# A change to a kernel

A Trainium2 kernel in Tile. Each change is traced through the code before it is run; then its result is given, and at the end why.

## The reference

~~~python
import jax, jax.numpy as jnp
from jax import lax
import numpy as np
D_MODEL = 1024
BATCH = 1
SEQ = 2048
DEPTH = 2
D_MIX = D_MODEL
GLA_HEADS = 4
GLA_DK = 64
GLA_DV = 128
GLA_WIDTH = GLA_HEADS * GLA_DV
GLA_KEY_WIDTH = GLA_HEADS * GLA_DK
GLA_GATE_RANK = 16
GLA_GATE_TEMP = 16.0
GLA_CHUNK = 64
MLA_HEADS = 4
MLA_NOPE = 128
MLA_ROPE = 64
MLA_QK = MLA_NOPE + MLA_ROPE
MLA_DV = 128
MLA_WIDTH = MLA_HEADS * MLA_DV
MLA_Q_RANK = 256
MLA_KV_RANK = 128
ROPE_THETA = 10000.0
Q_BLOCK = 128
EPS = 1e-6
IN_SPLITS = (GLA_KEY_WIDTH, GLA_KEY_WIDTH, GLA_WIDTH, GLA_GATE_RANK, GLA_WIDTH,
             MLA_Q_RANK, MLA_KV_RANK, MLA_ROPE, MLA_WIDTH)
D_IN = sum(IN_SPLITS)
kernel_name = "hymba_gla_mla_hybrid_trunk"
def rmsnorm(t, g):
    t32 = t.astype(jnp.float32)
    y = t32 * lax.rsqrt(jnp.mean(t32 * t32, axis=-1, keepdims=True) + EPS)
    return (y * g.astype(jnp.float32)).astype(t.dtype)
def apply_rope(t, cos, sin):
    half = t.shape[-1] // 2
    t32 = t.astype(jnp.float32)
    t1, t2 = t32[..., :half], t32[..., half:]
    return jnp.concatenate([t1 * cos - t2 * sin, t1 * sin + t2 * cos], axis=-1).astype(t.dtype)
def gla_mix(q, k, v, log_a, norm_g):
    B, S = q.shape[0], q.shape[1]
    n_chunks = S // GLA_CHUNK
    def to_chunks(t):
        return t.astype(jnp.float32).reshape(B, n_chunks, GLA_CHUNK, GLA_HEADS, -1).transpose(0, 3, 1, 2, 4)
    qc = to_chunks(q) * (GLA_DK ** -0.5)
    kc, vc, lac = to_chunks(k), to_chunks(v), to_chunks(log_a)
    b = jnp.cumsum(lac, axis=3)
    b_last = b[:, :, :, -1:, :]
    q_dec = qc * jnp.exp(b)
    k_inv = kc * jnp.exp(-b)
    k_end = kc * jnp.exp(b_last - b)
    causal = jnp.tril(jnp.ones((GLA_CHUNK, GLA_CHUNK), dtype=bool))
    a_intra = jnp.where(causal, jnp.einsum('bhnik,bhnjk->bhnij', q_dec, k_inv), 0.0)
    o_intra = jnp.einsum('bhnij,bhnjv->bhniv', a_intra, vc)
    chunk_update = jnp.einsum('bhnjk,bhnjv->bhnkv', k_end, vc)
    chunk_decay = jnp.exp(b_last[:, :, :, 0, :])
    def step(state, inp):
        decay, upd = inp
        return decay[..., None] * state + upd, state
    state0 = jnp.zeros((B, GLA_HEADS, GLA_DK, GLA_DV), jnp.float32)
    _, state_prev = lax.scan(step, state0,
                             (jnp.moveaxis(chunk_decay, 2, 0), jnp.moveaxis(chunk_update, 2, 0)))
    state_prev = jnp.moveaxis(state_prev, 0, 2)
    o_inter = jnp.einsum('bhnik,bhnkv->bhniv', q_dec, state_prev)
    o = (o_intra + o_inter).transpose(0, 2, 3, 1, 4).reshape(B, S, GLA_HEADS, GLA_DV)
    o = rmsnorm(o.astype(q.dtype), norm_g)
    return o.reshape(B, S, GLA_WIDTH)
def block_causal_attention(q, k, v):
    B, S = q.shape[0], q.shape[1]
    n_blocks = S // Q_BLOCK
    scale = MLA_QK ** -0.5
    kt = k.transpose(0, 2, 1, 3)
    vt = v.transpose(0, 2, 1, 3)
    qb = q.transpose(0, 2, 1, 3).reshape(B, MLA_HEADS, n_blocks, Q_BLOCK, MLA_QK).transpose(2, 0, 1, 3, 4)
    key_idx = jnp.arange(S)
    def one_block(args):
        q_blk, i = args
        s = jnp.einsum('bhqd,bhkd->bhqk', q_blk, kt).astype(jnp.float32) * scale
        q_idx = i * Q_BLOCK + jnp.arange(Q_BLOCK)
        s = jnp.where(key_idx[None, :] <= q_idx[:, None], s, -jnp.inf)
        p = jax.nn.softmax(s, axis=-1).astype(v.dtype)
        return jnp.einsum('bhqk,bhkd->bhqd', p, vt)
    o = lax.map(one_block, (qb, jnp.arange(n_blocks)))
    return o.transpose(1, 0, 3, 2, 4).reshape(B, S, MLA_HEADS * MLA_DV)
def setup_inputs(seed: int = 0) -> dict:
    key = jax.random.key(seed)
    ks = jax.random.split(key, 16)
    f32 = jnp.float32
    def w(k, shape, fan_in):
        return jax.random.normal(k, shape, f32) * (fan_in ** -0.5)
    def gain(k, shape):
        return 1.0 + 0.02 * jax.random.normal(k, shape, f32)
    x = jax.random.normal(ks[0], (BATCH, SEQ, D_MODEL), f32)
    offsets = jax.random.randint(ks[1], (BATCH, 1), 0, 1024, dtype=jnp.int32)
    positions = offsets + jnp.arange(SEQ, dtype=jnp.int32)[None, :]
    return {
        "x": x,
        "positions": positions,
        "norm_g": gain(ks[2], (DEPTH, D_MODEL)),
        "w_in": w(ks[3], (DEPTH, D_MODEL, D_IN), D_MODEL),
        "w_gla_gate_up": w(ks[4], (DEPTH, GLA_GATE_RANK, GLA_KEY_WIDTH), GLA_GATE_RANK),
        "b_gla_gate": 0.01 * jax.random.normal(ks[5], (DEPTH, GLA_KEY_WIDTH), f32),
        "gla_norm_g": gain(ks[6], (DEPTH, GLA_DV)),
        "mla_q_norm_g": gain(ks[7], (DEPTH, MLA_Q_RANK)),
        "w_uq": w(ks[8], (DEPTH, MLA_Q_RANK, MLA_HEADS * MLA_QK), MLA_Q_RANK),
        "mla_kv_norm_g": gain(ks[9], (DEPTH, MLA_KV_RANK)),
        "w_ukv": w(ks[10], (DEPTH, MLA_KV_RANK, MLA_HEADS * (MLA_NOPE + MLA_DV)), MLA_KV_RANK),
        "q_head_g": gain(ks[11], (DEPTH, MLA_QK)),
        "k_head_g": gain(ks[12], (DEPTH, MLA_QK)),
        "w_out": w(ks[13], (DEPTH, D_MIX, D_MODEL), D_MIX),
    }
def reference(x, positions, norm_g, w_in, w_gla_gate_up, b_gla_gate, gla_norm_g,
              mla_q_norm_g, w_uq, mla_kv_norm_g, w_ukv, q_head_g, k_head_g, w_out):
    B, S = x.shape[0], x.shape[1]
    split_idx = [int(v) for v in np.cumsum(IN_SPLITS)[:-1]]
    inv_freq = ROPE_THETA ** (-jnp.arange(0, MLA_ROPE, 2, dtype=jnp.float32) / MLA_ROPE)
    ang = positions.astype(jnp.float32)[..., None] * inv_freq
    cos = jnp.cos(ang)[:, :, None, :]
    sin = jnp.sin(ang)[:, :, None, :]
    for l in range(DEPTH):
        h = rmsnorm(x, norm_g[l])
        z = h @ w_in[l]
        (g_q, g_k, g_v, g_lr, g_gate,
         c_q, c_kv, k_pe, m_gate) = jnp.split(z, split_idx, axis=-1)
        gate_logit = (g_lr @ w_gla_gate_up[l] + b_gla_gate[l]).astype(jnp.float32)
        log_a = jax.nn.log_sigmoid(gate_logit) / GLA_GATE_TEMP
        o_gla = gla_mix(g_q.reshape(B, S, GLA_HEADS, GLA_DK),
                        g_k.reshape(B, S, GLA_HEADS, GLA_DK),
                        g_v.reshape(B, S, GLA_HEADS, GLA_DV),
                        log_a.reshape(B, S, GLA_HEADS, GLA_DK),
                        gla_norm_g[l])
        o_gla = o_gla * jax.nn.silu(g_gate)
        q = (rmsnorm(c_q, mla_q_norm_g[l]) @ w_uq[l]).reshape(B, S, MLA_HEADS, MLA_QK)
        kv = (rmsnorm(c_kv, mla_kv_norm_g[l]) @ w_ukv[l]).reshape(B, S, MLA_HEADS, MLA_NOPE + MLA_DV)
        k_nope, v = kv[..., :MLA_NOPE], kv[..., MLA_NOPE:]
        k_rope = jnp.broadcast_to(k_pe[:, :, None, :], (B, S, MLA_HEADS, MLA_ROPE))
        k = jnp.concatenate([k_nope, k_rope], axis=-1)
        q = rmsnorm(q, q_head_g[l])
        k = rmsnorm(k, k_head_g[l])
        q = jnp.concatenate([q[..., :MLA_NOPE], apply_rope(q[..., MLA_NOPE:], cos, sin)], axis=-1)
        k = jnp.concatenate([k[..., :MLA_NOPE], apply_rope(k[..., MLA_NOPE:], cos, sin)], axis=-1)
        o_mla = block_causal_attention(q, k, v) * jax.nn.silu(m_gate)
        x = x + jnp.concatenate([o_gla, o_mla], axis=-1) @ w_out[l]
    return x
_drawn_inputs = setup_inputs
def setup_inputs(seed=0):
    import zlib
    import numpy as np
    out = dict(_drawn_inputs(seed))
    spreads = {}
    factors = {'b_gla_gate': 8.0,
     'gla_norm_g': 4.583,
     'mla_q_norm_g': 8.0,
     'mla_kv_norm_g': 8.0,
     'q_head_g': 8.0,
     'k_head_g': 8.0}
    for name, (base, spread) in spreads.items():
        noise = np.random.default_rng([zlib.crc32(name.encode()), seed]).standard_normal(out[name].shape)
        drawn = base * np.exp(spread * noise) if base else spread * noise
        out[name] = __import__('jax').numpy.asarray(drawn.astype(out[name].dtype))
    for name, factor in factors.items():
        out[name] = (out[name] * factor).astype(out[name].dtype)
    return out
~~~

## The kernel

This version passes the check below. Parts that the changes do not touch are left out, as marked.

~~~python
import math
from contextlib import ExitStack
import numpy as np
import concourse.bass as bass
import concourse.tile as tile
from concourse import mybir
from concourse._compat import with_exitstack
F32 = mybir.dt.float32
F32R = mybir.dt.float32r
I32 = mybir.dt.int32
AF = mybir.ActivationFunctionType
ALU = mybir.AluOpType
AX = mybir.AxisListType
PSUM = bass.MemoryType.PSUM
DRAM = bass.MemoryType.DRAM
MARK = lambda nc, l: None
P = 128
S = 2048
D = 1024
NT = S // P
KT = D // P
DEPTH = 2
HEADS = 4
EPS = 1e-6
NUNITS = 12
QG = 256
NG = S // QG
NTP = 3
NQ = 4
NSTG = 3
WLX = (1, 0, 1)
YPX = 1
REST = 2.5
GST = 3
QPOS = [(0, 1), (0, 2), (0, 3)] + [(p, b) for p in range(1, 6) for b in (1, 3)] + [(6, 1), (6, 2), (6, 3)]
PRE = (1, 3, 5, 6)
PACE = [(2.4, 0.203, 1.9, 10.2, 3, 10),
        (2.1, 0.227, 5.8, 4.0, 3, 4)]
PEO = {mybir.EngineType.PE}
BOOT = {mybir.EngineType.PE, mybir.EngineType.Activation, mybir.EngineType.DVE}
C_ID, C_MASK, C_GM, C_TRI, C_IND, C_IF = 0, 128, 256, 384, 512, 514
C_TOT = 546
@with_exitstack
def trunk(ctx: ExitStack, tc: tile.TileContext, x, positions, norm_g, w_in, w_up, b_up, gla_g,
          mq_g, w_uq, mkv_g, w_ukv, q_g, k_g, w_out, consts, out):
    nc = tc.nc
    V, A, T, G = nc.vector, nc.scalar, nc.tensor, nc.gpsimd
    def dma(o, i):
        nc.sync.dma_start(out=o, in_=i)
    cp = ctx.enter_context(tc.tile_pool(name="cp", bufs=1))
    lp = ctx.enter_context(tc.tile_pool(name="lp", bufs=2))
    up = ctx.enter_context(tc.tile_pool(name="up", bufs=NUNITS))
    dp = ctx.enter_context(tc.tile_pool(name="dp", bufs=1, space=DRAM))
    cst = cp.tile([P, C_TOT], F32, name="cst")
    ident = cst[:, C_ID:C_ID + P]
    mask = cst[:, C_MASK:C_MASK + P]
    gmask = cst[:, C_GM:C_GM + P]
    tri_r = cp.tile([P, P], F32R, name="tri_r")
    ind = cst[:, C_IND:C_IND + 2]
    lat = cp.tile([P, 3, S], F32, name="lat")
    kpe = cp.tile([P, NT, 64], F32, name="kpe")
    cos = cp.tile([P, NT, 32], F32, name="cos")
    sin = cp.tile([P, NT, 32], F32, name="sin")
    nsin = cp.tile([P, NT, 32], F32, name="nsin")
    sspe = cp.tile([P, NT], F32, name="sspe")
    rstd = cp.tile([P, DEPTH, NT], F32, name="rstd")
    xd = [dp.tile([P, D], F32, name=f"xd{t}") for t in range(NT)]
    gd = [dp.tile([P, 512], F32, name=f"gd{t}") for t in range(NT)]
    yd = [dp.tile([P, KT, QG], F32, name=f"yd{g}") for g in range(NG)]
    qd = [dp.tile([P, HEADS, 2, 192], F32, name=f"qd{g}") for g in range(NG)]
    def unit(shape, dt, name):
        return up.tile(shape, dt, tag="u", name=name)
    def tr(o, i):
        k = i.shape[0]
        T.transpose(o, i, ident[:k, :k])
    def mm3(o, lh, ll, rh, rl, start, stop):
        T.matmul(o, lhsT=lh, rhs=rh, start=start, stop=False)
        T.matmul(o, lhsT=lh, rhs=rl, start=False, stop=False)
        T.matmul(o, lhsT=ll, rhs=rh, start=False, stop=stop)
    def rsq(pool, v, n, y, tag):
        l = pool.tile([P, n], F32, tag=tag + "l", name="rl")
        A.activation(out=l, in_=v, func=AF.Ln)
        y0 = pool.tile([P, n], F32, tag=tag + "y", name="ry")
        A.activation(out=y0, in_=l, func=AF.Exp, scale=-0.5)
        q = pool.tile([P, n], F32, tag=tag + "q", name="rq")
        V.tensor_tensor(out=q, in0=y0, in1=y0, op=ALU.mult)
        V.tensor_tensor(out=q, in0=q, in1=v, op=ALU.mult)
        V.tensor_scalar(out=q, in0=q, scalar1=-0.5, scalar2=1.5, op0=ALU.mult, op1=ALU.add)
        V.tensor_tensor(out=y, in0=y0, in1=q, op=ALU.mult)
    def addeps(v):
        V.tensor_scalar(out=v, in0=v, scalar1=EPS, scalar2=None, op0=ALU.add)
    def logsig(pool, z, n, tag, bufs=2, a=None):
        if a is None:
            a = pool.tile([P, n], F32, tag=tag, name="ls_a", bufs=bufs)
        A.activation(out=a, in_=z, func=AF.Abs)
        A.activation(out=a, in_=a, func=AF.Exp, scale=-1.0)
        A.activation(out=a, in_=a, func=AF.Ln, bias=1.0)
        V.scalar_tensor_tensor(out=a, in0=z, scalar=0.0, in1=a, op0=ALU.min, op1=ALU.subtract)
        return a
    def silu(pool, z, tag, a=None):
        a = logsig(pool, z, 512, tag, a=a)
        A.activation(out=a, in_=a, func=AF.Exp)
        V.tensor_tensor(out=a, in0=z, in1=a, op=ALU.mult)
        return a
    hd = [dp.tile([P, KT, P], F32, name=f"hd{t}") for t in range(NT)]
    od = [dp.tile([P, 512], F32, name=f"od{t}") for t in range(NT)]
    tc.keep_in_program_order(A.preload_act_table_set("natural_log_exp_and_others"))
    pos_i = sin.rearrange("p t c -> p (t c)")[0:NT, 0:P].bitcast(I32)
    pos_f = cos.rearrange("p t c -> p (t c)")[0:NT, 0:P]
    def rotary(pool, ps):
        tr(ps[:, 0:NT], pos_f)
        pos = pool.tile([P, NT], F32, name="pos", bufs=1)
        V.tensor_copy(pos, ps[:, 0:NT])
        ang = pool.tile([P, NT, 32], F32, tag="osn", name="ang")
        V.tensor_tensor(out=ang, in0=pos.unsqueeze(2).broadcast_to([P, NT, 32]),
                        in1=cst[:, C_IF:C_IF + 32].unsqueeze(1).broadcast_to([P, NT, 32]), op=ALU.mult)
        kk = pool.tile([P, NT, 32], F32, tag="osn", name="kk")
# ... lines 118 to 139 left out
    def rope(eng, pool, o, i, n, c, s, ns, tag, u=None):
        if u is None:
            u = pool.tile([P, n, 64], F32, tag=tag, name="ropeu", bufs=1)
        c2 = c.unsqueeze(2).broadcast_to([P, n, 2, 32])
        eng.tensor_tensor(out=u.rearrange("p n (a b) -> p n a b", a=2),
                          in0=i.rearrange("p n (a b) -> p n a b", a=2), in1=c2, op=ALU.mult)
        w = pool.tile([P, n, 64], F32, tag=tag + "w", name="ropew", bufs=1)
        eng.tensor_tensor(out=w[:, :, 0:32], in0=i[:, :, 32:64], in1=ns, op=ALU.mult)
        eng.tensor_tensor(out=w[:, :, 32:64], in0=i[:, :, 0:32], in1=s, op=ALU.mult)
        eng.tensor_tensor(out=o, in0=u, in1=w, op=ALU.add)
    def layer_g8(l):
        g8 = lp.tile([P, KT], F32, name="g8")
        dma(g8, norm_g[l].rearrange("(k p) -> p k", p=P))
        smalls[l]["g8"] = g8
    def layer_small(l):
        def sdma(o, i):
            (nc.gpsimd if l == 0 else nc.sync).dma_start(out=o, in_=i)
        r = smalls[l]
        r["glag"] = lp.tile([P, 1], F32, name="glag")
        sdma(r["glag"], gla_g[l].rearrange("(k p) -> p k", p=P))
        r["mqg"] = lp.tile([P, 2], F32, name="mqg")
        sdma(r["mqg"], mq_g[l].rearrange("(k p) -> p k", p=P))
        r["mkvg"] = lp.tile([P, 1], F32, name="mkvg")
        sdma(r["mkvg"], mkv_g[l].rearrange("(k p) -> p k", p=P))
        qk2 = lp.tile([P, 2], F32, name="qk2")
        sdma(qk2[:, 0:1], q_g[l, 0:P].rearrange("(k p) -> p k", p=P))
        sdma(qk2[:, 1:2], k_g[l, 0:P].rearrange("(k p) -> p k", p=P))
        r["gqk"] = lp.tile([P, 1], F32, name="gqk")
        r["gqr"] = lp.tile([P, 64], F32, name="gqr")
        sdma(r["gqr"], q_g[l, P:192].partition_broadcast(P))
        r["gkr"] = lp.tile([P, 64], F32, name="gkr")
        sdma(r["gkr"], k_g[l, P:192].partition_broadcast(P))
        w3 = lp.tile([96, 256], F32, name="w3", bufs=1)
# ... lines 173 to 176 left out
        r["w3"] = lp.tile([96, 256], F32R, name="w3r", bufs=1)
        def finish_w3():
            w = r["w3"]
            tc.keep_in_program_order(A.activation(out=w, in_=w3, func=AF.Copy))
            tc.keep_in_program_order(V.tensor_tensor(out=w[64:96, :], in0=w3[64:96, :], in1=w[64:96, :].bitcast(F32),
                                                     op=ALU.subtract))
        r["finish_w3"] = finish_w3
        def finish():
            sc = 192.0 ** -0.5
            tc.keep_in_program_order(V.tensor_tensor(out=r["gqk"], in0=qk2[:, 0:1], in1=qk2[:, 1:2], op=ALU.mult))
            tc.keep_in_program_order(V.tensor_scalar(out=r["gqk"], in0=r["gqk"], scalar1=sc, scalar2=None, op0=ALU.mult))
            tc.keep_in_program_order(V.tensor_scalar(out=r["gqr"], in0=r["gqr"], scalar1=sc, scalar2=None, op0=ALU.mult))
        r["finish"] = finish
    def wchunk(stage, kk, src, cols, n, name, scale, lo=None, us=None, halves=(0, 1)):
        us, pieces = wpieces(stage, kk, src, cols, n, name, scale, lo, us, halves)
        for load, split in pieces:
            load()
            split()
        return us
    def wpieces(stage, kk, src, cols, n, name, scale, lo=None, us=None, halves=(0, 1)):
# ... lines 197 to 199 left out
        def load(half, k0):
            if k0 == 0:
                for part in "hl":
                    us[part, half] = unit([P, 4, n], F32R, f"{name}_{part}{half}")
            st = sts[half, k0] = stage(half, k0)
            r0 = half * 512 + k0 * P
            for c, c_src, w in cols:
                dma(st[:, :, c:c + w], src[r0:r0 + kk * P, c_src:c_src + w].rearrange("(k p) c -> p k c", p=P))
        def split(half, k0):
            st = sts.pop((half, k0))
            hi, ll = us["h", half][:, k0:k0 + kk, :], us["l", half][:, k0:k0 + kk, :]
            if scale[0] == "rows":
                for k in range(kk):
                    g = scale[1][:, half * 4 + k0 + k:half * 4 + k0 + k + 1]
                    if lo is G and k % 2 == 1:
                        G.tensor_scalar(out=st[:, k, :], in0=st[:, k, :], scalar1=g, scalar2=None, op0=ALU.mult)
                        A.activation(out=hi[:, k, :], in_=st[:, k, :], func=AF.Copy)
                        G.tensor_tensor(out=ll[:, k, :], in0=st[:, k, :], in1=hi[:, k, :].bitcast(F32),
                                        op=ALU.subtract)
                        continue
                    A.activation(out=hi[:, k, :], in_=st[:, k, :], func=AF.Copy, scale=g)
                    V.scalar_tensor_tensor(out=ll[:, k, :], in0=st[:, k, :], scalar=g,
                                           in1=hi[:, k, :].bitcast(F32), op0=ALU.mult, op1=ALU.subtract)
            elif half == 0 and lo is V:
                A.activation(out=hi, in_=st, func=AF.Copy, scale=scale[1])
                V.scalar_tensor_tensor(out=ll, in0=st, scalar=scale[1], in1=hi.bitcast(F32),
                                       op0=ALU.mult, op1=ALU.subtract)
            else:
                if half == 0:
                    A.activation(out=st, in_=st, func=AF.Copy, scale=scale[1])
                A.activation(out=hi, in_=st, func=AF.Copy)
                lo.tensor_tensor(out=ll, in0=st, in1=hi.bitcast(F32), op=ALU.subtract)
        keys = [(half, k0) for half in halves for k0 in range(0, 4, kk)]
        return us, [(lambda i=i: load(*i), lambda i=i: split(*i)) for i in keys]
    def split_small(stage, src, n, g, hi, lo):
        sv = stage()[:, 0:n]
        dma(sv, src)
        A.activation(out=hi, in_=sv, func=AF.Copy, scale=g)
        V.scalar_tensor_tensor(out=lo, in0=sv, scalar=g, in1=hi.bitcast(F32), op0=ALU.mult, op1=ALU.subtract)
    def wk(us, k, n):
        return us["h", k // 4][:, k % 4, 0:n], us["l", k // 4][:, k % 4, 0:n]
    smalls = [{} for _ in range(DEPTH)]
    wi, wo = {}, {}
    COLS = {"mi": ([(0, 1552, 448), (448, 1024, 16)], 464), "qk": ([(0, 0, 512)], 512),
            "v": ([(0, 512, 512)], 512), "gt": ([(0, 1040, 512)], 512), "mg": ([(0, 2000, 512)], 512)}
    def pool_stage(pool, kk, tag="stg", bufs=3):
        return lambda n: (lambda half, k0: pool.tile([P, kk, 512], F32, tag=tag, name="stg", bufs=bufs)[:, :, 0:n])
    def wi_pieces(l, which, stage, kk=2, lo=None):
        cols, n = COLS[which]
        wi[which], pieces = wpieces(stage, kk, w_in[l], cols, n, f"w{which}{l}", ("rows", smalls[l]["g8"]),
                                    lo)
        return pieces
    def load_wi(l, which, wp):
        for load, split in wi_pieces(l, which, pool_stage(wp, 2)(COLS[which][1])):
            load()
            split()
    def boot_stage(which):
        got = {}
        def stage(half, k0):
            if half not in got:
                got[half] = unit([P, 4, COLS[which][1]], F32, f"boot{which}{half}")
            return got[half][:, k0:k0 + 2, :]
        return stage
    def block(o, hT, us, n, ins=None):
        for k in range(KT):
            MARK(nc, 'proj')
            wh, wl = wk(us, k, n)
            mm3(o[:, 0:n], hT[:, 0, k, :], hT[:, 1, k, :], wh, wl, k == 0, k == KT - 1)
            for f in (ins or {}).get(k, ()):
                f()
    def open_work(st, l):
        wp = st.enter_context(tc.tile_pool(name=f"wp{l}", bufs=2, reuse_waits="tile"))
        pp = st.enter_context(tc.tile_pool(name=f"pp{l}", bufs=1, space=PSUM, reuse_waits="tile"))
        return wp, pp
    def acc(pp, name):
        return pp.tile([P, 512], F32, tag="acc", name=name, bufs=4)
    def gps(pp, shape, name):
        return pp.tile(shape, F32, tag="g", name=name, bufs=3)
    def x_tile(wp, name):
        return wp.tile([P, D], F32, tag="x", name=name, bufs=3)
    def hT_tile(wp, name):
        return wp.tile([P, 2, KT, P], F32R, tag="hT", name=name)
    def pass1(l, wp, pp, w1):
        sm = smalls[l]
        lr = w1.tile([P, 2, 3, 32], F32R, name="lr", bufs=1)
        Z = w1.tile([P, 2, 256], F32, name="Z", bufs=1)
# ... lines 286 to 289 left out
        def prep_x(t):
            MARK(nc, f'prep{t}')
            xt = x_tile(wp, "xt")
            dma(xt, x[0, t * P:(t + 1) * P, :] if l == 0 else xd[t])
            xs[t] = xt
        def prep_r(t, n=2):
            if l == 0:
                v = w1.tile([P, 2], F32, tag="xv", name="xv")
                for i in range(n):
                    sq = wp.tile([P, D], F32, tag="stg", name="sq", bufs=3)
                    A.activation(out=sq, in_=xs[t + i], func=AF.Square, scale=1.0 / 32.0, accum_out=v[:, i:i + 1])
                addeps(v[:, 0:n])
                rsq(w1, v[:, 0:n], n, rstd[:, l, t:t + n], f"xr{n}")
            for i in range(n):
                V.tensor_scalar(out=xs[t + i], in0=xs[t + i], scalar1=rstd[:, l, t + i:t + i + 1], scalar2=None,
                                op0=ALU.mult)
        def prep_t(t, half, spare=False):
            MARK(nc, 'prep')
            if half == 0:
                hTs[t] = hT_tile(wp, "hT"), w1.tile([P, KT, P], F32, tag="hf", name="hf", bufs=1)
            xt, (hT, hf) = xs[t], hTs[t]
            ps = gps(pp, [P, 4, P], "tp") if spare else pp.tile([P, 4, P], F32, tag="tp", name="tp")
# ... lines 312 to 321 left out
        def lat_chain(t, mi):
# ... lines 323 to 326 left out
            v2 = w1.tile([P, 2], F32, name="v2")
            jk = w1.tile([P, 256], F32, tag="jk", name="jk", bufs=1)
# ... lines 329 to 334 left out
            r2 = w1.tile([P, 2], F32, name="r2")
            rsq(w1, v2, 2, r2, "lr2")
            ln = w1.tile([P, 512], F32, tag="vs", name="ln")
# ... lines 338 to 341 left out
        def lat_t(t):
            MARK(nc, f'latT{t}')
            ps = gps(pp, [P, 4, P], "tp")
            ln = lns.pop(t)
            for j in range(3):
                tr(ps[:, j, :], ln[:, j * P:(j + 1) * P])
            A.activation(out=lat[:, :, t * P:(t + 1) * P], in_=ps[:, 0:3, :], func=AF.Copy)
        def gates_a(t):
            MARK(nc, f'gate-a{t}')
            ps = gps(pp, [P, 4, P], "tp")
            tr(ps[0:96, 0, :], lr[:, t % 2].rearrange("p a b -> p (a b)").bitcast(F32))
            lrT = w1.tile([96, P], F32R, name="lrT", bufs=1)
            A.activation(out=lrT, in_=ps[0:96, 0, :], func=AF.Copy)
            lrTs[t] = lrT
        def gates_b(t):
            MARK(nc, f'gate-b{t}')
            lg = gps(pp, [P, 512], "lg")
            T.matmul(lg[:, 0:256], lhsT=lrTs.pop(t), rhs=sm["w3"], start=True, stop=True)
            la = logsig(w1, lg[:, 0:256], 256, "la", 1)
            lah = w1.tile([P, 2, 256], F32R, name="lah", bufs=1)
            A.activation(out=lah[:, 0, :], in_=la, func=AF.Copy)
            V.tensor_tensor(out=lah[:, 1, :], in0=la, in1=lah[:, 0, :].bitcast(F32), op=ALU.subtract)
            las[t] = la, lah
        def gates_c(t):
            MARK(nc, f'gate-c{t}')
            la, lah = las.pop(t)
            bp = gps(pp, [P, 512], "bp")
            for i in range(2):
# ... lines 370 to 373 left out
            ep = w1.tile([P, 256], F32, name="ep", bufs=1)
            en = w1.tile([P, 256], F32, name="en", bufs=1)
            es = w1.tile([P, 2, 2], F32, name="es", bufs=3)
# ... lines 377 to 381 left out
        def gla_b(t, qk):
            MARK(nc, f'gla-b{t}')
            ep, en, es = gts.pop(t)
            qkp = w1.tile([P, 512], F32, name="qkp", bufs=1)
            V.scalar_tensor_tensor(out=qkp[:, 0:256], in0=qk[:, 0:256], scalar=0.125, in1=ep,
# ... lines 387 to 389 left out
            if t > 0:
                dd = w1.tile([P, 2], F32, name="dd")
                V.tensor_tensor(out=dd, in0=es[:, :, 0], in1=e2p[0], op=ALU.mult)
                Tt = w1.tile([P, 2, 256], F32, name="Tt", bufs=1)
# ... lines 394 to 396 left out
                Tr = wp.tile([P, 2, 2, 256], F32R, tag="x", name="Tr", bufs=3)
                A.activation(out=Tr[:, 0], in_=Tt, func=AF.Copy)
                V.tensor_tensor(out=Tr[:, 1], in0=Tt, in1=Tr[:, 0].bitcast(F32), op=ALU.subtract)
            kq = wp.tile([P, 4, 256], F32R, tag="stg", name="kq", bufs=3)
# ... lines 401 to 404 left out
        def gla_qT(t):
            MARK(nc, f'gla-qT{t}')
            qkp, kq = glas[t]["qkp"], glas[t]["kq"]
            ps = gps(pp, [P, 4, P], "tp")
            for j in range(4):
                tr(ps[:, j, :], qkp[:, j * P:(j + 1) * P])
            qkT = w1.tile([P, 4, P], F32, name="qkT", bufs=1)
# ... lines 412 to 417 left out
        def gla_at(t):
            MARK(nc, f'gla-at{t}')
            qkT = glas[t]["qkT"]
            am = w1.tile([P, 4, P], F32, name="am", bufs=1)
            ats = [gps(pp, [P, 2, P], "at") for _ in range(2)]
            for p in range(2):
                for r in range(2):
# ... lines 425 to 431 left out
        def gla_v(t, vp):
            MARK(nc, f'gla-v{t}')
            vs = w1.tile([P, 512], F32, tag="vs", name="vs")
            A.activation(out=vs, in_=vp, func=AF.Copy)
            vr = wp.tile([P, 2, 512], F32R, tag="stg", name="vr", bufs=3)
            A.activation(out=vr[:, 0, :], in_=vp, func=AF.Copy)
            V.tensor_tensor(out=vr[:, 1, :], in0=vs, in1=vr[:, 0, :].bitcast(F32), op=ALU.subtract)
            glas[t]["vs"], glas[t]["vr"] = vs, vr
# ... lines 440 to 452 left out
        def gla_o(t):
            MARK(nc, f'gla-o{t}')
            gl = glas.pop(t)
            Tr, kq, am, vs = gl["Tr"], gl["kq"], gl["am"], gl["vs"]
            op = acc(pp, "op")
            if t > 0:
                for p in range(2):
                    qs, o = slice(p * P, (p + 1) * P), op[:, p * 256:(p + 1) * 256]
                    for i, (a, b) in enumerate(((0, 0), (0, 1), (1, 0))):
                        T.matmul(o, lhsT=kq[:, 2 + a, qs], rhs=Tr[:, b, p, :], start=(p == 0 and i == 0), stop=False,
                                 skip_group_check=True)
# ... lines 464 to 467 left out
            v4 = w1.tile([P, 4], F32, name="v4")
            jk = w1.tile([P, 256], F32, tag="jk", name="jk", bufs=1)
# ... lines 470 to 473 left out
            r4 = w1.tile([P, 4], F32, name="r4")
            rsq(w1, v4, 4, r4, "r4")
            osn = w1.tile([P, 512], F32, tag="osn", name="osn")
# ... lines 477 to 480 left out
        def tail(t):
            return {2: [lambda: gla_kv(t)], 4: [lambda: gla_o(t)]}
        def go(f, *a):
            return lambda: f(*a)
        def merge(*ds):
            r = {}
            for d in ds:
                for k, v in d.items():
                    r.setdefault(k, []).extend(v)
            return r
        boot = {}
        def pair(p):
            a, b = 2 * p, 2 * p + 1
            more = b + 1 < NT
            bt = [{k[1]: v for k, v in boot.items() if k[0] == i and p == 0} for i in range(4)]
            mi = acc(pp, "mi")
            block(mi, hTs[a][0], wi["mi"], 464,
                  merge(bt[0], tail(a - 1) if p else {}, {3: [go(prep_t, b, 0)], 6: [go(prep_t, b, 1)]} if p else
                        {1: [go(prep_t, b, 0)], 3: [go(prep_t, b, 1, True)]}))
            lat_chain(a, mi)
            if p == 0:
                sm["finish_w3"]()
                if l == 0:
                    A.activation(out=tri_r, in_=cst[:, C_TRI:C_TRI + P], func=AF.Copy)
            mi = acc(pp, "mi")
            block(mi, hTs[b][0], wi["mi"], 464, merge({3 if p else 5: [go(gates_a, a)], 5 if p else 7: [go(gates_b, a)]}, bt[1]))
            lat_chain(b, mi)
            if p == 1 and l == 0:
# ... lines 509 to 512 left out
            if not more:
                for which, blks in (("gt", (2, 3)), ("mg", (4, 5))):
                    pc = wi_pieces(l, which, pool_stage(wp, 2)(512))
                    for i, (load, split) in enumerate(pc):
                        wl.setdefault(blks[i // 2], {})[2 + 4 * (i % 2)] = [load, split]
            qk = acc(pp, "qk")
            block(qk, hTs[a][0], wi["qk"], 512,
                  merge({1: [go(lat_t, a)], 4: [go(gates_c, a)], 5: [go(gates_a, b)]}, bt[2], wl.get(2, {}),
                        {0: [go(prep_x, b + 1)]} if more else {}))
            gla_b(a, qk)
            vp = acc(pp, "vp")
            block(vp, hTs[a][0], wi["v"], 512,
                  merge({0: [go(gates_b, b)], 1: [go(lat_t, b)], 3: [go(gla_qT, a)], 6: [go(gla_at, a), go(gates_c, b)]}, bt[3],
                        wl.get(3, {})))
            gla_v(a, vp)
            qk = acc(pp, "qk")
            block(qk, hTs[b][0], wi["qk"], 512,
                  merge(tail(a), {0: [go(prep_x, b + 2), go(prep_r, b + 1)], 6: [go(prep_t, b + 1, 0)]} if more
                        else {0: [go(pass2.prep, l, wp, 0)]}, wl.get(4, {})))
            gla_b(b, qk)
            vp = acc(pp, "vp")
            block(vp, hTs[b][0], wi["v"], 512,
                  merge({3: [go(gla_qT, b)], 6: [go(gla_at, b)]},
                        {1: [go(prep_t, b + 1, 1)]} if more else {}, wl.get(5, {})))
            gla_v(b, vp)
        with tc.manual_schedule(engines=BOOT if l == 0 else PEO):
# ... lines 539 to 545 left out
                dma(cst[:, 0:C_MASK], consts[:, 0:C_MASK])
                prep_x(1)
                for load, _ in pm[1:]:
                    load()
                layer_small(0)
                for load, _ in pq:
                    load()
                dma(pos_i, positions.rearrange("a (t p) -> (a t) p", p=P))
                dma(cst[:, C_MASK:C_TOT], consts[:, C_MASK:C_TOT])
                prep_r(0, 1)
                pm[0][1]()
                prep_t(0, 0)
                prep_r(1, 1)
                pm[1][1]()
                prep_t(0, 1, True)
                pm[2][1]()
                pm[3][1]()
                pv[0][0]()
                pv[1][0]()
                boot.update({(0, 4): [pq[0][1]], (0, 6): [pq[1][1]], (1, 2): [pq[2][1]],
                             (1, 5): [pq[3][1], pv[2][0]], (2, 1): [pv[0][1], pv[3][0]], (2, 4): [pv[1][1]],
                             (2, 7): [pv[2][1]], (3, 2): [pv[3][1]]})
            else:
                prep_x(1)
                load_wi(l, "v", wp)
                prep_r(0)
                prep_t(0, 0)
                prep_t(0, 1, True)
            pair(0)
            sm["finish"]()
        for p in range(1, NT // 2):
            pair(p)
        gt = acc(pp, "gt")
        block(gt, pass2.hT[0], wi["gt"], 512, merge(tail(NT - 1), {0: [go(pass2.prep, l, wp, 1)]}))
        return gt
    class pass2:
        hT = {}
        @staticmethod
        def prep(l, wp, t):
            MARK(nc, f'prep{t}')
            hf = x_tile(wp, "hf2")
            dma(hf, hd[t].rearrange("p k c -> p (k c)"))
            hT = hT_tile(wp, "hT2")
            hv = hf.rearrange("p (k c) -> p k c", k=KT)
            A.activation(out=hT[:, 0], in_=hv, func=AF.Copy)
            V.tensor_tensor(out=hT[:, 1], in0=hv, in1=hT[:, 0].bitcast(F32), op=ALU.subtract)
            pass2.hT[t] = hT
        @staticmethod
        def run(l, wp, pp, w2, gt0):
            sm = smalls[l]
            go = lambda f, *a: (lambda: f(*a))
            qun = {}
            def alloc_q(h, g):
                if g // 2 not in qun:
                    qun[g // 2] = unit([P, 2, 4, QG], F32R, f"q{l}{g}")
                u = qun[g // 2]
                return u[:, g % 2, 0:2, :], u[:, g % 2, 2:4, :]
            stage = lambda name: wp.tile([P, 2, 512], F32, tag="stg", name=name, bufs=3)
            gens = Gens(l, w2, lambda name: acc(pp, name).rearrange("p (a b) -> p a b", a=2),
                        lambda: gps(pp, [P, 2, 256], "tp"), alloc_q,
                        lambda: stage("stg")[:, 0, :], 1)
            for b in range(NT // 4):
                ts_ = slice(4 * b, 4 * b + 4)
                rope(G, w2, kpe[:, ts_, :], kpe[:, ts_, :], 4, cos[:, ts_, :], sin[:, ts_, :], nsin[:, ts_, :],
                     "qr")
            uq = w2.tile([P, 2, 2, 768], F32R, name="uq", bufs=1)
            for k in range(2):
                for c in range(2):
                    cs = slice(c * 384, c * 384 + 384)
                    split_small(gens.ast, w_uq[l, k * P:(k + 1) * P, cs], 384, sm["mqg"][:, k:k + 1],
                                uq[:, 0, k, cs], uq[:, 1, k, cs])
            def queries(t):
                tok = slice(t * P, (t + 1) * P)
                lh = w2.tile([P, 2, P], F32R, tag="kh", name="lh", bufs=1)
                ll = w2.tile([P, 2, P], F32R, tag="kl", name="ll", bufs=1)
                G.tensor_copy(lh, lat[:, 0:2, tok])
                G.tensor_tensor(out=ll, in0=lat[:, 0:2, tok], in1=lh.bitcast(F32), op=ALU.subtract)
                v4 = w2.tile([P, HEADS], F32, name="vq")
                r4 = w2.tile([P, HEADS], F32, name="rq")
                qs = stage("qs").rearrange("p a b -> p (a b)")[:, 0:768].rearrange("p (h c) -> p h c", h=HEADS)
                qr = w2.tile([P, HEADS, 64], F32, name="qr", bufs=1)
                qps = []
                MARK(nc, f'Gq{t}')
                for c in range(2):
                    qp = acc(pp, "qp")[:, 0:384]
                    for k in range(2):
                        cs = slice(c * 384, c * 384 + 384)
                        mm3(qp, lh[:, k, :], ll[:, k, :], uq[:, 0, k, cs], uq[:, 1, k, cs], k == 0, k == 1)
                    qps += [qp[:, 0:192], qp[:, 192:384]]
                for h, qp in enumerate(qps):
                    A.activation(out=qs[:, h, :], in_=qp, func=AF.Square, scale=192.0 ** -0.5, accum_out=v4[:, h:h + 1])
                addeps(v4)
                rsq(w2, v4, HEADS, r4, "rq")
                for h, qp in enumerate(qps):
                    if h % 2:
                        V.tensor_scalar(out=qs[:, h, 0:128], in0=qp[:, 0:128], scalar1=r4[:, h:h + 1], scalar2=None,
                                        op0=ALU.mult)
                    else:
                        A.activation(out=qs[:, h, 0:128], in_=qp[:, 0:128], func=AF.Copy, scale=r4[:, h:h + 1])
                    V.scalar_tensor_tensor(out=qr[:, h, :], in0=qp[:, 128:192], scalar=r4[:, h:h + 1],
                                           in1=sm["gqr"], op0=ALU.mult, op1=ALU.mult)
                bc = lambda z: z[:, t:t + 1, :].broadcast_to([P, HEADS, 32])
                rope(G, w2, qs[:, :, 128:192], qr, HEADS, bc(cos), bc(sin), bc(nsin), "qr",
                     u=qs[:, :, 128:192])
                dma(qd[t // 2][:, :, t % 2, :], qs)
            ys = {}
            def gate_y(t, gt):
                MARK(nc, f'gla-s{t}')
                on = stage("on")[:, 0, :]
                dma(on, od[t])
                sg = silu(w2, gt, "sg")
                V.tensor_tensor(out=on, in0=on, in1=sg, op=ALU.mult)
                ys[t] = on
            def out_t(t):
                MARK(nc, f'gla-y{t}')
                y = ys.pop(t)
                ps = gps(pp, [P, 4, P], "tp")
                for j in range(4):
                    tr(ps[:, j, :], y[:, j * P:(j + 1) * P])
                yT = w2.tile([P, 4, P], F32, name="yT", bufs=1)
                A.activation(out=yT, in_=ps, func=AF.Copy)
                q0 = (t % 2) * P
                dma(yd[t // 2][:, 0:4, q0:q0 + P], yT)
            def gate_m(t, mg):
                if t == NT - 1:
                    z = unit([P, 2, 512], F32, f"z{l}")
                    A.activation(out=z[:, 0, :], in_=mg, func=AF.Copy)
                    gens.rest = z
                    return
                MARK(nc, f'silu{t}')
                sg = silu(w2, mg, "sg")
                dma(gd[t], sg)
            ins = {}
            def at(p, blk, k, f):
                ins.setdefault((p, blk), {}).setdefault(k, []).append(f)
            for t, (p, blk) in enumerate(QPOS):
                at(p, blk, 2, go(queries, t))
            for g, p in enumerate(PRE):
                at(p, 0, 2, go(gens.lat, 0, g))
                at(p, 0, 6, go(gens.kv, 0, g))
                pt = p if g < 2 else NT // 2 - 1
                at(pt, 2, 3 * (g % 2) + 1, go(gens.t, 0, g))
                at(pt, 2, 3 * (g % 2) + 2, go(gens.tr, 0, g))
            for p in range(NT // 2):
                a, b = 2 * p, 2 * p + 1
                more = b + 1 < NT
                if p:
                    at(p, 0, 0, go(pass2.prep, l, wp, b))
                at(p, 2, 5, go(out_t, a))
                if more:
                    at(p, 3, 0, go(pass2.prep, l, wp, b + 1))
                at(p, 3, 5, go(out_t, b))
                if p:
                    gt = acc(pp, "gt")
                    block(gt, pass2.hT[a], wi["gt"], 512, ins.get((p, 0)))
                else:
                    gt = gt0
                gate_y(a, gt)
                gt = acc(pp, "gt")
                block(gt, pass2.hT[b], wi["gt"], 512, ins.get((p, 1)))
                gate_y(b, gt)
                for i, t in ((2, a), (3, b)):
                    mg = acc(pp, "mg")
                    block(mg, pass2.hT[t], wi["mg"], 512, ins.get((p, i)))
                    gate_m(t, mg)
            return gens
    class Gens:
        def __init__(self, l, pool, alloc_acc, alloc_tp, alloc_q, alloc_st, wub):
            self.wub = wub
            self.l, self.pool, self.acc, self.tp, self.aq, self.ast = l, pool, alloc_acc, alloc_tp, alloc_q, alloc_st
            self.wus, self.kvs, self.qs, self.gst = {}, {}, {}, {}
        def load_wu(self, h):
            uk = self.pool.tile([P, 2, 256], F32R, name="uk", bufs=self.wub)
            split_small(self.ast, w_ukv[self.l, :, h * 256:(h + 1) * 256], 256, smalls[self.l]["mkvg"],
                        uk[:, 0, :], uk[:, 1, :])
            self.wus[h] = uk
        def lat(self, h, g):
            MARK(nc, f'Gl{h}{g}')
            l, pool = self.l, self.pool
            if h not in self.wus:
                self.load_wu(h)
            half, gl = g // 4, (g % 4) * QG
            tok = slice(g * QG, (g + 1) * QG)
            if gl == 0:
                self.kvs[h, "kn", half] = unit([P, 2, 1024], F32R, f"kn{l}{h}{half}")
                self.kvs[h, "v", half] = unit([P, 2, 8, P], F32R, f"v{l}{h}{half}")
                if half == 0:
                    self.kvs[h, "kr"] = unit([P, S], F32R, f"kr{l}{h}")
            st = pool.tile([P, 2, 384], F32, name="gst", bufs=GST if self.wub > 1 else 2)
            dma(st[:, :, 0:192], qd[g][:, h])
            kh = pool.tile([P, QG], F32R, tag="kh", name="kh", bufs=1)
            kl = pool.tile([P, QG], F32R, tag="kl", name="kl", bufs=1)
            A.activation(out=kh, in_=lat[:, 2, tok], func=AF.Copy)
            V.tensor_tensor(out=kl, in0=lat[:, 2, tok], in1=kh.bitcast(F32), op=ALU.subtract)
            self.gst[h, g] = st, kh, kl
        def kv(self, h, g):
            MARK(nc, f'Gk{h}{g}')
            pool = self.pool
            uk = self.wus[h]
            vv = self.kvs[h, "v", g // 4]
            st, kh, kl = self.gst[h, g]
            v2 = pool.tile([P, 2], F32, name="vk")
            r2 = pool.tile([P, 2], F32, name="rk")
            kvp = self.acc("kvp")
            for i in range(2):
                ts_ = slice(i * P, (i + 1) * P)
                mm3(kvp[:, i, :], kh[:, ts_], kl[:, ts_], uk[:, 0, :], uk[:, 1, :], True, True)
            for i in range(2):
                A.activation(out=st[:, i, 256:384], in_=kvp[:, i, 0:128], func=AF.Square, scale=192.0 ** -0.5,
                             accum_out=v2[:, i:i + 1])
            V.scalar_tensor_tensor(out=v2, in0=v2, scalar=EPS, in1=sspe[:, 2 * g:2 * g + 2],
                                   op0=ALU.add, op1=ALU.add)
            rsq(pool, v2, 2, r2, "rk")
            vh = vv[:, 0, 2 * (g % 4):2 * (g % 4) + 2, :]
            vl = vv[:, 1, 2 * (g % 4):2 * (g % 4) + 2, :]
# ... lines 761 to 767 left out
        def t(self, h, g):
# ... lines 769 to 772 left out
            kn = self.kvs[h, "kn", half]
            ps = self.tp()
            for i in range(2):
                tr(ps[:, 0, i * P:(i + 1) * P], st[:, i, 256:384])
# ... lines 777 to 785 left out
        def tr(self, h, g):
            MARK(nc, f'Gr{h}{g}')
            qn, qrr, st = self.gst.pop((h, g))
            kr = self.kvs[h, "kr"]
            tok = slice(g * QG, (g + 1) * QG)
            ps = self.tp()
            for i in range(2):
                tr(ps[:, 0, i * P:(i + 1) * P], st[:, i, 128:256])
# ... lines 794 to 801 left out
    def phase_b(l, pre):
        sm = smalls[l]
        goff, gratio, slead, slast, vlead, ypos = PACE[l]
        with tc.tile_pool(name=f"bp{l}", bufs=2, reuse_waits="tile") as bpl, \
                tc.tile_pool(name=f"bps{l}", bufs=1, space=PSUM, reuse_waits="tile") as bps:
            def alloc_q(h, g):
                q = bpl.tile([P, 4, QG], F32R, name="q", bufs=NQ)
                return q[:, 0:2, :], q[:, 2:4, :]
            gens = Gens(l, bpl, lambda name: bps.tile([P, 2, 256], F32, tag="acc", name=name, bufs=2),
                        lambda: bps.tile([P, 2, 256], F32, tag="tp", name="tp", bufs=NTP), alloc_q,
                        lambda: bpl.tile([P, 512], F32, tag="stg", name="stg", bufs=NSTG), 2)
# ... lines 813 to 817 left out
            def scores(h, g):
                qn, qrr = gens.qs.pop((h, g))
                kr = kvs[h, "kr"]
                rl = bpl.tile([P, 2], F32, name="rl", bufs=3)
# ... lines 822 to 824 left out
                for i in range(2):
# ... lines 826 to 833 left out
                    mx = bpl.tile([P, 5], F32, name="mx", bufs=3)
                    m = 1
                    for b in range(nbank):
# ... lines 837 to 840 left out
                        sp = bps.tile([P, 512], F32, tag="s", name="sp", bufs=7 - 2 - NTP)
# ... lines 842 to 858 left out
                    nm = bpl.tile([P, 1], F32, name="nm", bufs=3)
# ... lines 860 to 866 left out
            def values(h, g):
                MARK(nc, f'V{h}{g}')
                pu, rl = pts.pop((h, g))
                gt = bpl.tile([P, 2, P], F32, name="gt")
                for i in range(2):
# ... lines 872 to 876 left out
                o = bps.tile([P, QG], F32, tag="o", name="o")
                def tpose(kp):
                    last = kp == g
                    ps = bps.tile([P, 2, 256], F32, tag="tp", name="tp", bufs=NTP)
# ... lines 881 to 886 left out
                    ph = bpl.tile([P, 2, QG], F32R, name="ph", bufs=3)
                    pl = bpl.tile([P, 2, QG], F32R, name="pl", bufs=3)
# ... lines 889 to 902 left out
                for kp in range(g + 1):
# ... lines 904 to 908 left out
                    MARK(nc, f'V{h}{g}')
                    ph, pl = queue.pop(0)
                    for j in range(2):
                        kb = 2 * kp + j
# ... lines 913 to 919 left out
                    if kp == max(0, g - 2):
                        MARK(nc, f'V{h}{g}')
                        ps = bps.tile([P, 2, 256], F32, tag="tp", name="tp", bufs=NTP)
                        for i in range(2):
                            tr(ps[:, 0, i * P:(i + 1) * P], gt[:, i, :])
                        gT = bpl.tile([P, QG], F32, name="gT")
# ... lines 926 to 928 left out
                yT = bpl.tile([P, QG], F32, name="yT")
# ... lines 930 to 955 left out
            def pump(upto):
                while gtime[0] < upto and gdone[0] - max(k, npre) + 1 < NQ:
                    if nlat[0] + 1 < nst and steps[nlat[0] + 1][1] == 4 and vdone_n[0] < 8 * steps[nlat[0] + 1][0] - 1:
                        return
                    c = next(gs, None)
                    if c is None:
                        return
                    gtime[0] += c
            def gate_rest():
                z = pre.rest
                sg = silu(None, z[:, 0, :], "sg", a=z[:, 1, :])
                dma(gd[NT - 1], sg)
            def need(k):
                while gdone[0] < k:
                    gtime[0] += next(gs)
            WL = [G if z else None for z in WLX]
            YP = G if YPX else None
            def load_wo(c, half, lo=None):
                wo[c] = wchunk(lambda hf, k0: bpl.tile([P, 512], F32, tag="stg", name="stg", bufs=NSTG).unsqueeze(1),
                               1, w_out[l], [(0, c * 512, 512)], 512, f"wo{c}_{l}", ("gla", sm["glag"]), lo,
                               us=wo.get(c), halves=(half,))
            wo.clear()
            svt = 0.0
            vg_ = None
            for k, (h, g) in enumerate(steps):
                need(k + 1)
                if k == nst - 4:
# ... lines 983 to 1011 left out
            def ypre(t):
                yT = unit([P, 2, KT, P], F32R, f"yT{l}{t}")
                for hf in range(2):
                    ks = slice(hf * 4, hf * 4 + 4)
                    st = bpl.tile([P, 512], F32, tag="stg", name="stg", bufs=NSTG).rearrange("p (k c) -> p k c", k=4)
                    dma(st, yd[0][:, ks, t * P:(t + 1) * P])
                    A.activation(out=yT[:, 0, ks, :], in_=st, func=AF.Copy)
                    (YP or V).tensor_tensor(out=yT[:, 1, ks, :], in0=st, in1=yT[:, 0, ks, :].bitcast(F32), op=ALU.subtract)
                return yT
            yT = []
            for i, _ in enumerate(vg_):
                if i == ypos:
                    yT.append(ypre(0))
            yT.append(ypre(1))
            return yT
    def phase_c(l, wp, pp, yT01):
# ... lines 1028 to 1032 left out
        def yload(t):
            st = None
            if t > 1:
                st = wp.tile([P, KT, P], F32, tag="stg", name="yst", bufs=3)
                q0 = (t % 2) * P
                dma(st, yd[t // 2][:, :, q0:q0 + P])
            xt = x_tile(wp, "xo")
            dma(xt, x[0, t * P:(t + 1) * P, :] if l == 0 else xd[t])
            ys[t] = st, xt
        def yprep(t):
            st, xt = ys[t]
            if t < 2:
                ys[t] = yT01[t], xt
                return
            yT = hT_tile(wp, "yTs")
            A.activation(out=yT[:, 0], in_=st, func=AF.Copy)
            V.tensor_tensor(out=yT[:, 1], in0=st, in1=yT[:, 0].bitcast(F32), op=ALU.subtract)
            ys[t] = yT, xt
        def half(t, c, ins):
            yT, xt = ys[t]
            ps = acc(pp, "co")
            block(ps, yT, wo[c], 512, ins)
            V.tensor_tensor(out=xt[:, c * 512:(c + 1) * 512], in0=ps, in1=xt[:, c * 512:(c + 1) * 512], op=ALU.add)
# ... lines 1056 to 1059 left out
            if more:
                dma(xd[t], xt)
                v = wp.tile([P, 1], F32, tag="xv", name="xv")
                sq = wp.tile([P, D], F32, tag="stg", name="sq", bufs=3)
# ... lines 1064 to 1066 left out
            else:
                dma(out[0, t * P:(t + 1) * P, 512:1024], xt[:, 512:1024])
        go = lambda f, *a: (lambda: f(*a))
        wm = []
        yload(0)
# ... lines 1072 to 1074 left out
        for p in range(NT // 2):
            a, b = 2 * p, 2 * p + 1
            last = b + 1 == NT
            if p == 1 and more:
                wm = wi_pieces(l + 1, "mi", pool_stage(wp, 2)(COLS["mi"][1]))
            wl = [go(lambda f: (f[0](), f[1]()), wm.pop(0))] if wm else []
            half(a, 0, {0: [go(yprep, b)] if p else [], 4: wl})
            half(b, 0, None)
            if last and more:
                load_wi(l + 1, "qk", wp)
            half(a, 1, {} if last else {0: [go(yload, b + 1)]})
            half(b, 1, {} if last else {0: [go(yprep, b + 1), go(yload, b + 2)]})
    pre = None
    for l in range(DEPTH + 1):
        with ExitStack() as st:
            wp, pp = open_work(st, l)
            with tc.manual_schedule(engines=PEO):
                if l > 0:
                    phase_c(l - 1, wp, pp, yT01)
                if l < DEPTH:
                    with tc.tile_pool(name=f"w1{l}", bufs=2, reuse_waits="tile") as w1:
                        gt = pass1(l, wp, pp, w1)
                    with tc.tile_pool(name=f"w2{l}", bufs=2, reuse_waits="tile") as w2:
# ... lines 1098 to 1100 left out
_INS = ["x", "positions", "norm_g", "w_in", "w_gla_gate_up", "b_gla_gate", "gla_norm_g", "mla_q_norm_g", "w_uq",
# ... lines 1102 to 1116 left out
def kernel(**inputs):
# ... lines 1118 to 1121 left out
    for name in _INS:
        a = np.ascontiguousarray(inputs[name])
        arrays[f"in_{name}"] = a
        args.append(nc.dram_tensor(f"in_{name}", a.shape, mybir.dt.from_np(a.dtype), kind="ExternalInput").ap())
    arrays["in_consts"] = _consts()
    args.append(nc.dram_tensor("in_consts", (P, C_TOT), F32, kind="ExternalInput").ap())
    args.append(nc.dram_tensor("out", (1, S, D), F32, kind="ExternalOutput").ap())
# ... lines 1129 to 1133 left out
~~~

## The check

Each version is built for the chip and then run in the instruction-level simulator with its race detector on. The run must end, and the outputs must be finite and agree with the reference within bounds. A version can fail by a data race, a semaphore race, a deadlock, NaN or inf, wrong values, a read of memory that it has not written, or a refusal by the build. The simulator fills memory that was never written with NaN and refuses most reads of bytes that still belong to an earlier tile. Tile gives a tile its slot at its first write; tiles of one tag take their slots in the order in which the code first writes them, while other ready work may be reordered; a deadlock over slots is found when the kernel is built. The race detector takes semaphore waits and drains, with what follows from them, as order. Queue order serves between TensorE's matmuls and transposes, except in the row-tile case below; on another engine it does not order a compute instruction's write after an earlier compute instruction's read, whatever the distance. It also counts as data races, when nothing orders them, two engines on one PSUM bank and 32-partition quadrant, reads included; two matmuls from different row tiles of one tiling mode into one bank and quadrant; and two Pool instructions in which different Q7 cores both read or both write the same 16 partitions, the cores being counted from each operand's start partition. A wait on an engine's compute instruction covers its earlier compute instructions. Most reads of SBUF or PSUM bytes last written under another tensor's name are refused, padding included.

## Change 1, to the kernel above

~~~diff
--- before.py
+++ after.py
@@ -32,8 +32,9 @@
 YPX = 1
 REST = 2.5
 GST = 3
-QPOS = [(0, 1), (0, 2), (0, 3)] + [(p, b) for p in range(1, 6) for b in (1, 3)] + [(6, 1), (6, 2), (6, 3)]
-PRE = (1, 3, 5, 6)
+QPOS = [(0, 3), (1, 1), (1, 3), (2, 1), (2, 3), (3, 0)] + [(p, b) for p in range(3, 7) for b in (1, 3)] + [(7, 0), (7, 1)]
+QK = (6, 2)
+PRE = (2, 4, 5, 6)
 PACE = [(2.4, 0.203, 1.9, 10.2, 3, 10),
         (2.1, 0.227, 5.8, 4.0, 3, 4)]
 PEO = {mybir.EngineType.PE}
@@ -614,12 +615,16 @@
                     cs = slice(c * 384, c * 384 + 384)
                     split_small(gens.ast, w_uq[l, k * P:(k + 1) * P, cs], 384, sm["mqg"][:, k:k + 1],
                                 uq[:, 0, k, cs], uq[:, 1, k, cs])
-            def queries(t):
+            qlats = {}
+            def qlat(t):
                 tok = slice(t * P, (t + 1) * P)
                 lh = w2.tile([P, 2, P], F32R, tag="kh", name="lh", bufs=1)
                 ll = w2.tile([P, 2, P], F32R, tag="kl", name="ll", bufs=1)
                 G.tensor_copy(lh, lat[:, 0:2, tok])
                 G.tensor_tensor(out=ll, in0=lat[:, 0:2, tok], in1=lh.bitcast(F32), op=ALU.subtract)
+                qlats[t] = lh, ll
+            def queries(t):
+                lh, ll = qlats.pop(t)
                 v4 = w2.tile([P, HEADS], F32, name="vq")
                 r4 = w2.tile([P, HEADS], F32, name="rq")
                 qs = stage("qs").rearrange("p a b -> p (a b)")[:, 0:768].rearrange("p (h c) -> p h c", h=HEADS)
@@ -627,7 +632,7 @@
                 qps = []
                 MARK(nc, f'Gq{t}')
                 for c in range(2):
-                    qp = acc(pp, "qp")[:, 0:384]
+                    qp = (acc(pp, "qp") if c else pp.tile([P, 512], F32, tag="tp", name="qp"))[:, 0:384]
                     for k in range(2):
                         cs = slice(c * 384, c * 384 + 384)
                         mm3(qp, lh[:, k, :], ll[:, k, :], uq[:, 0, k, cs], uq[:, 1, k, cs], k == 0, k == 1)
@@ -678,14 +683,15 @@
             ins = {}
             def at(p, blk, k, f):
                 ins.setdefault((p, blk), {}).setdefault(k, []).append(f)
-            for t, (p, blk) in enumerate(QPOS):
-                at(p, blk, 2, go(queries, t))
             for g, p in enumerate(PRE):
                 at(p, 0, 2, go(gens.lat, 0, g))
                 at(p, 0, 6, go(gens.kv, 0, g))
                 pt = p if g < 2 else NT // 2 - 1
                 at(pt, 2, 3 * (g % 2) + 1, go(gens.t, 0, g))
                 at(pt, 2, 3 * (g % 2) + 2, go(gens.tr, 0, g))
+            for t, (p, b) in enumerate(QPOS):
+                at(p - (b == 0), (b - 1) % 4, QK[0], go(qlat, t))
+                at(p, b, QK[1], go(queries, t))
             for p in range(NT // 2):
                 a, b = 2 * p, 2 * p + 1
                 more = b + 1 < NT
~~~

### Trace

1. Hunks in order.
 - Constants: `QPOS` gets new positions, `QK = (6, 2)` is new, and `PRE` goes from (1,3,5,6) to (2,4,5,6). These set the time of `qd`, `kh`/`kl`, `gst`, `stg` and unit accesses.
 - `queries` is split. `qlat(t)` writes `lh`, `ll` (pool `w2`, tags "kh"/"kl", bufs=1) on Pool and stores them in `qlats`; `queries` pops them.
 - The first `qp` (c=0) moves from tag "acc" to `pp` tag "tp". The second stays in "acc".
 - The registration loops: `PRE` is now registered first, then `qlat` and `queries` for each `QPOS` entry.

2. The positions, by hand. `QPOS` is (0,3), (1,1), (1,3), (2,1), (2,3), (3,0), then eight entries (3,1) to (6,3), then (7,0), (7,1). That is 6+8+2 = 16, so t runs 0 to 15 and every token tile is covered.
 `queries(t)` sits at k=2 of its block. `qlat(t)` sits at k=6 of block `(p - (b == 0), (b - 1) % 4)`: b=1 gives (p,0), b=3 gives (p,2), b=0 gives (p-1,3).
 Block (0,0) is computed in `pass1` as `gt0`, so any insertion keyed (0,0) would never run. Is one made? t=0 gives `qlat` at (0,2). t=1 at (1,1) gives (1,0), which runs since `if p:` holds. t=5 at (3,0) gives (2,3), and t=14 gives (6,3). None lands on (0,0), so every `qlats.pop(t)` finds its entry.

3. Does any `gens.lat` read `qd` before it is written? `dma(st[:, :, 0:192], qd[g][:, h])` needs t=2g and 2g+1.
 - g=0 at (2,0) needs t=0,1, placed at (0,3) and (1,1).
 - g=1 at (4,0) needs t=2,3, placed at (1,3) and (2,1).
 - g=2 at (5,0) needs t=4,5, placed at (2,3) and (3,0).
 - g=3 at (6,0) needs t=6,7, placed at (3,1) and (3,3).
 All are earlier in code, and `dma(qd[t // 2][:, :, t % 2, :], qs)` writes all heads of its half. `qd` is a pool DRAM tile, so the write-to-read dependency is tracked. Groups 4 to 7 are complete by (7,1), before `phase_b`. This closes.

4. The single slots "kh"/"kl" are shared by `lh` (256 elements, `[P, 2, P]`) and `kh` (`[P, QG]`, 256 elements). With one slot, a second tile read on PE before the last reader of the first comes up on PE would be a deadlock. Does a `lat`…`kv` span overlap a `qlat`…`queries` span?
 - p=2: `lat(0,0)` at (2,0) k=2, `kv` at (2,0) k=6, and `qlat(3)` also at (2,0) k=6. The list order decides which comes first. `PRE` is now registered first, so `kv` runs before `qlat`, and its `mm3(kvp..., kh[:, ts_], ...)` is issued before the slot is wanted again.
 - p=4, 5, 6: the same pattern, with `qlat` for (p,1) after `kv`.
 - Before each `lat`, the last query is at (p-1,3) k=2: (1,3), (3,3), (4,3), (5,3). The slot is consumed there, and no `qlat` sits at (p-1,3) k=6 for those p, since only (3,0) and (7,0) make one.
 - p=3: `qlat(5)` at (2,3) k=6 follows `queries(4)` at (2,3) k=2. `queries(5)` at (3,0) k=2 precedes `qlat(6)` at (3,0) k=6. 3 is not in `PRE`.
 - p=7: `qlat(14)` at (6,3) k=6 follows `queries(13)`. `qlat(15)` at (7,0) k=6 follows `queries(14)`. 7 is not in `PRE`.
 No span overlaps another.

5. Could `gens.t` still read `kh` after `kv`? Its body is partly left out. The printed lines of `t` and `tr` transpose only `st`, and the hidden lines are not guessed at. For g=0 a `lh` write stands between `kv` and `t`: formerly the query at (1,1), now `qlat(3)` at (2,0) k=6. That relation is no new kind of reuse, and no printed line in `t` names `kh`.

6. `gst` in `w2` has 2 buffers (`wub` is 1). g=0 is taken at p=2 and finished at (2,2) by `tr`. g=1 is taken at p=4 and finished at (4,2). g=2 and g=3, at p=5 and 6, are held to (7,2). At most two are live, so this closes. The units `kn`, `v`, `kr` are first written at p=2 rather than p=1, still before the `q` unit taken for `t(0,0)` and long before `z`. Unit order is unchanged.

7. PSUM. `pp` has bufs=1; its tags are "acc" (4), "g" (3) and "tp" (1), eight one-bank slots. "tp" already holds `[P, 4, P]` F32 = 2048 bytes per partition in `prep_t`, and the new `[P, 512]` F32 is also 2048 bytes, one bank. There is no growth. The Trainium skill's PSUM page limits one matmul output to a bank; 384 columns fit.
 In `pass2` no other printed code takes "tp", as `gps` uses tag "g". The last `pass1` "tp" tile is read out in `prep_t`, partly left out.
 Accumulation: c=0 and c=1 live in different banks, each with `start` at k=0, so one group's clear cannot touch the other. Only columns 0 to 383 are read, all of them written.

8. With a single "tp" slot, does PE wait on something behind itself? `queries(t)` c=0 needs the slot released by `queries(t-1)`: Square, the scaled copies and the `qr` product. Those need `v4` of all four heads, hence the c=1 matmuls of t-1, which PE issued before. They need `qs` (stg) and `qr` (bufs=1), the latter released by Pool's `rope` of t-2. Everything points backwards. "acc" demand falls by one per query, so the block's own `gt`/`mg`, `kvp` and one `qp` compete for four slots.

9. `stg` has 3 slots. `on` of tile a lives from the end of (p,0) to (p,2) k=5, and `on` of b from the end of (p,1) to (p,3) k=5.
 - (0,3) k=2: only `on` of b is held, plus `qs`.
 - (3,0) and (7,0) k=2: no `on` is held.
 - (7,1) k=2: `on(14)` and `qs(15)`, then `on(15)` makes three, and `qs(15)` needs only ACT, DVE, Pool and its DMA to go.
 - `load_wu` at (2,0) takes its stage with no `on` held.
 Is there a circular wait? None is found.

10. Order between engines. Pool writes `lh`, `ll` from `lat`, which `pass1` wrote; PE reads them later; Pool's next write waits on the tile's release by PE. These are ordinary pool tiles, and Tile puts in the waits. The Pool operands all start at partition 0, so cores stay on their own partitions, and Pool touches no PSUM. ACT and DVE both read the "tp" bank (h=0 by `A.activation`, h=1 by `V.tensor_scalar`); Tile orders two engines on one bank within a tensor.

11. Python scope. `queries` no longer defines `tok`, and no later line in it uses `tok`; `bc` uses `t`. `go(qlat, t)` binds t at once. The loop names `p`, `b` are reassigned in the following loop. Nothing is left undefined.

12. Weighing. The riskiest new access is Pool's write of `lh` in (p,0) k=6, in the slot that `kv` reads at the same k. It is closed because `queries`, the PE reader of that `lh`, sits in (p,1), after `kv` at (p,0) k=6. The one-slot "tp" tile is the second risk, closed by its backward-only waits. No fault was met, so the forecast is a pass. The remaining doubt lies in the left-out lines of `t` and `prep_t`.

Verdict before the run: it passes the check (chance of passing: 90 in 100).

### Result

The version passed the check.

## Why change 1 passed

A near version produced NaN or inf:

~~~text
NonfiniteError: qd0_115 has 24576 nan elements, 50%
~~~

From that version to this one:

~~~diff
--- before.py
+++ after.py
@@ -33,7 +33,7 @@
 REST = 2.5
 GST = 3
-QPOS = [(0, 3), (1, 1), (1, 3), (2, 0)] + [(p, b) for p in range(2, 7) for b in (1, 3)] + [(7, 0), (7, 1)]
+QPOS = [(0, 3), (1, 1), (1, 3), (2, 1), (2, 3), (3, 0)] + [(p, b) for p in range(3, 7) for b in (1, 3)] + [(7, 0), (7, 1)]
 QK = (6, 2)
-PRE = (1, 3, 5, 6)
+PRE = (2, 4, 5, 6)
 PACE = [(2.4, 0.203, 1.9, 10.2, 3, 10),
         (2.1, 0.227, 5.8, 4.0, 3, 4)]
~~~

The tightest place is group 0 of `qd`. `gens.lat(0, 0)` runs `dma(st[:, :, 0:192], qd[g][:, h])`, which reads both token halves of `qd[0]`. They are written by `dma(qd[t // 2][:, :, t % 2, :], qs)` in `queries(0)` and `queries(1)`. The code does not check this: Tile can order a read after only those writes that stand earlier in the code, so the positions in `QPOS` and `PRE` must do it.

Here `queries(0)` and `queries(1)` sit in blocks (0,3) and (1,1), and `PRE = (2, 4, 5, 6)` puts `lat(0, 0)` in (2,0). Groups 1 to 3 are read in (4,0), (5,0) and (6,0), after their later tiles in (2,1), (3,0) and (3,3).

The near version kept (0,3) and (1,1) but had `PRE = (1, 3, 5, 6)`, so group 0 was read in (1,0), before `queries(1)`. The message fits exactly: one head's read is 128·2·192 = 49152 elements, and the missing half is 24576, the 50% reported on `qd0_115`. Its groups 1 to 3 were already in order. That unwritten DRAM reads as NaN is the checker's rule. On a chip the read would return whatever the DRAM held (not run).

The trace in hindsight. The forecast was right. Step 3 decided it: it lists writer and reader blocks for groups 0 to 3, and the recount agrees, with `queries(1)` in (1,1) ahead of `lat` in (2,0). Step 6, though, puts the first writes of `kn` and `kr` before the `q` unit, and the printed lines do not show that: in `Gens` they fetch `kn` only in `t` and `kr` only in `tr`, which takes over the `qn` that `t` made. Step 12 ranked the `kh` slot and the "tp" tile as the riskiest places, while the near run broke at the `qd` order of step 3; the trace did close that place. Step 4's list order also recounts: `kv` is registered before `qlat(3)` at (2,0) k=6. The pass settles, for the simulator, the doubts over the left-out lines of `t` and `prep_t`, on which steps 5 and 7 partly rested.

To carry over. When a change delays producers placed by a schedule table, list for each group the block of its last write and of its first read, and check that the read comes later in the code; Tile's tracking cannot order a read after a write that is issued later.
